# A change to a kernel

A Trainium2 kernel in raw Bass. Each change is traced through the code before it is run; then its result is given, and at the end why.

## The inputs

From the reference program:

~~~python
D_MODEL = 1024
BATCH = 1
SEQ = 256
DEPTH = 1
MIX_WIDTH = D_MODEL
SGU_GROUPS = 4
SGU_CH = D_MODEL // 8
SGU_WIDTH = SGU_GROUPS * SGU_CH
CHUNK = 128
DIFF_HEADS = 4
DIFF_QK_DIM = D_MODEL // 16
DIFF_V_DIM = 2 * DIFF_QK_DIM
DIFF_QK_WIDTH = DIFF_HEADS * 2 * DIFF_QK_DIM
DIFF_WIDTH = DIFF_HEADS * DIFF_V_DIM
Q_BLOCK = 128
IN_WIDTH = 2 * SGU_WIDTH + 2 * DIFF_QK_WIDTH + DIFF_WIDTH
MEM_LEN = 256
MEM_HEADS = 4
MEM_HEAD_DIM = D_MODEL // MEM_HEADS
MEM_WIDTH = MEM_HEADS * MEM_HEAD_DIM
N_GROUPS = 4
EXPERTS_PER_GROUP = 8
N_EXPERTS = N_GROUPS * EXPERTS_PER_GROUP
TOP_K = 2
D_EXPERT = D_MODEL // 2
EXPERT_BLOCK = 128
RMS_EPS = 1e-6
LN_EPS = 1e-5
DEPTH_2 = 2
N_A_LAYERS = (DEPTH_2 + 1) // 2
N_B_LAYERS = DEPTH_2 - N_A_LAYERS
HEAD_DIM = 64
MEM_WIDTH_2 = MEM_HEADS * HEAD_DIM
PRIMARY_WIDTH = D_MODEL - MEM_WIDTH_2
B_HEADS = PRIMARY_WIDTH // HEAD_DIM
CONV_CH = PRIMARY_WIDTH
CONV_WIDTH = 31
D_FF = 256 * ((8 * D_MODEL // 3 + 255) // 256)
MOBA_BLOCK = 256
def setup_inputs(seed=0):
    out = dict(first_inputs(seed))
    for name, value in second_inputs(seed + 1).items():
        if name != "x":
            out[name + "_2"] = value
    return out
def setup_inputs(seed=0):
    import zlib
    import numpy as np
    out = dict(_drawn_inputs(seed))
    spreads = {}
    factors = {'sgu_ln_b': 4.055,
     'lambda_k1': 4.47,
     'lambda_q2': 4.519,
     'norm_xq': 2.751,
     'norm_mem': 3.775,
     'b_router_group': 18.62,
     'b_router_expert': 7.278,
     'ffn1_norm_g_2': 8.0,
     'mix_norm_g_2': 8.0,
     'mem_norm_g_2': 8.0,
     'mem_q_norm_g_2': 8.0,
     'mem_k_norm_g_2': 8.0,
     'ffn2_norm_g_2': 8.0,
     'a_dw_bias_2': 33.752,
     'a_ln_g_2': 64.0,
     'a_ln_b_2': 64.0,
     'kv_norm_g_2': 36.081,
     'k_norm_g_2': 33.023,
     'b_q_norm_g_2': 40.185}
    for name, (base, spread) in spreads.items():
        noise = np.random.default_rng([zlib.crc32(name.encode()), seed]).standard_normal(out[name].shape)
        drawn = base * np.exp(spread * noise) if base else spread * noise
        out[name] = __import__('jax').numpy.asarray(drawn.astype(out[name].dtype))
    for name, factor in factors.items():
        out[name] = (out[name] * factor).astype(out[name].dtype)
    return out
~~~

## The kernel

This version passes the check below. Parts that the changes do not touch are left out, as marked.

~~~python
from contextlib import ExitStack
import concourse.bass as bass
import numpy as np
from concourse import mybir
P = 128
F32 = mybir.dt.float32
F32R = mybir.dt.float32r
BF16 = mybir.dt.bfloat16
I32 = mybir.dt.int32
U32 = mybir.dt.uint32
ALU = mybir.AluOpType
ACT = mybir.ActivationFunctionType
AX = mybir.AxisListType.X
TOK = 256
TT = TOK // P
D = 1024
KT = D // P
CW = 256
# ... lines 19 to 21 left out
D_FF = 2816
PAIRS = D_FF // CW
# ... lines 24 to 26 left out
EG = 4
# ... lines 28 to 33 left out
CAUSAL_W = 384
C_ID, C_ONES, C_BLK, C_ROT, C_LT, C_TRIL, C_ND, C_CAUSAL, C_SLOT, C_GRP, C_THR, C_FREQ, C_END = (
# ... lines 36 to 42 left out
    for half in (0, 64):
# ... lines 44 to 57 left out
    for half in (0, 64):
        c[half:half + 16, C_FREQ] = np.tile(freq, 2)
    return c
G_MIX, G_XQ, G_MEM, G_FFN1, G_MIX2, G_MEM2, G_FFN2, G_KV, G_LNG, G_LNB, G_DWB, G_SGUB, G_A = (
    0, 8, 16, 24, 40, 56, 72, 88, 96, 102, 108, 114, 118)
CONV_TAPS, CONV_TILES = 31, 6
TAP_GROUPS = [(j, 4) for j in range(0, CONV_TAPS, 4)]
PE_TAPS = 12
TAP_GROUPS += [(j, 2) for j in range(0, PE_TAPS, 4)]
DW_ROWS = CONV_TAPS * CONV_TILES
G_DW, G_HEAD = 128, 128 + DW_ROWS
G_END = G_HEAD + 6
HG_MQ, HG_MK, HG_K, HG_Q = 0, 2, 4, 5
# ... lines 71 to 107 left out
def build(nc, ins, consts, out):
# ... lines 109 to 112 left out
    ffn_starts = [starts[f"ffn{i}"] for i in range(4)]
    in_ffn = {c for s in ffn_starts for c in range(s, s + 3 * PAIRS)}
    with ExitStack() as ctx:
# ... lines 116 to 119 left out
        ps = [ctx.enter_context(nc.psum_tensor(f"bank{i}", [P, 512], F32)) for i in range(8)]
# ... lines 121 to 133 left out
        xhi = [x[:, :, 0, :] for x in x_both]
# ... lines 135 to 142 left out
        cst = sb("cst", [P, C_END])
# ... lines 144 to 156 left out
        before = cst[:, C_LT:C_LT + P]
# ... lines 158 to 202 left out
        nmax, psum_e, rsum = take(8), take(8), take(8)
# ... lines 204 to 214 left out
        half_rstd, kv_rstd, kv_sq, query_sq = take(2), take(2), take(2), take(2)
# ... lines 216 to 231 left out
        chunk_used = sem("chunk_used")
        evac_a, evac_v = sem("evac_a"), sem("evac_v")
        ss_ready, ms_ready, rt_ready, xn_ready = [sem(n) for n in ("ss_ready", "ms_ready", "rt_ready", "xn_ready")]
        tr_done, xhi_ready, xlo_ready = sem("tr_done"), sem("xhi_ready"), sem("xlo_ready")
        s_full, nm_ready, e_ready, p_ready, t_done, pt_ready, o_done, o_hi, o_evac = [sem(n) for n in (
# ... lines 237 to 245 left out
        h_ready = sem("h_ready")
        outer_half = sem("outer_half")
# ... lines 248 to 251 left out
        ffn_half, h_tile = sem("ffn_half"), sem("h_tile")
# ... lines 253 to 270 left out
        moe_done, out_done = sem("moe_done"), sem("out_done")
# ... lines 272 to 279 left out
        last_mix = starts["ffn2"] + 3 * PAIRS
        act_evac = set(range(0, 4)) | set(range(22, 26)) | set(range(last_mix, last_mix + 10))
        evac_count, seen = {}, {"a": 0, "v": 0}
        for c in linear:
            e = "a" if c in act_evac else "v"
            seen[e] += 1
# ... lines 286 to 291 stand in the diff
            a, col, kind = plan[c]
            if kind == "cols":
# ... lines 294 to 299 left out
        def gain_col(gain, k):
            return ffn_gain[:, k:k + 1] if gain == "ffn" else cols[:, gain + k:gain + k + 1]
# ... lines 302 to 311 left out
        def prob_slot(u):
            if u >= 8 and u % 4 < 2:
                return xn[:, 0, 512 * (u % 4):512 * (u % 4) + 512]
            return prob[:, u % 2, :]
        def gate_sums(q):
            return FT * q if q < 1 else FT * (2 * q - 1)
        def stat_cols(u, tt=None):
            s = 2 * (u % 2 if u < 8 else u % 4)
            return slice(s, s + 2) if tt is None else slice(s + tt, s + tt + 1)
        def slot_free(u):
            return u // 2 if u < 8 else max(4, u - 7)
# ... lines 323 to 327 left out
        def fill_bank(fill):
            if fill // 4 == KV_TURN:
                return ps[fill % 4]
            if fill // 4 == MIXED_TURN:
                return ps[4 + (fill + 2) % 4]
            return ps[4 + fill % 4 if fill // 4 in WIDE_TURNS else 6 + fill % 2]
# ... lines 334 to 339 left out
        def _(sp):
# ... lines 341 to 352 left out
            def load_expert(x, parity, slot, sem_):
                a = ins[("w_gate", "w_up", "w_down")[slot // 2]][0].rearrange("e (p k) n -> p e (k n)", p=P)
                dst = expert_pair(parity, slot).rearrange("p (o s) n -> p o (s n)", o=1)
# ... lines 356 to 382 left out
            sp.wait_ge(main["y_full"], 2 * EXPERTS)
            sp.wait_ge(extra_ready, 1)
            extra = sp.value_load(extra_i[0:1, 0:1], min_val=0, max_val=MAX_ROUNDS - 1)
            with sp.If(extra > 0):
                with sp.Fori(0, extra) as r:
                    with sp.Fori(0, EXPERTS) as x:
                        sp.wait_ge(over["spread"], EXPERTS * r + x + 1)
                        for slot in (0, 2, 4):
                            load_expert(x, 1, slot, over_in)
            for i in range(2):
                sp.wait_ge(m2_kv, 1 + i)
                load_chunk(moe_at + 4 + i)
            c = moe_at + RAW
            while c < n_chunks:
                if c - RAW in ffn_starts:
                    s = c - RAW
                    gate, up, down = (plan[s + j][0] for j in range(3))
                    with sp.Fori(1, PAIRS // 2) as i:
                        for j in range(RAW):
                            sp.wait_ge(lo_ready, s + 6 * i + (j - RAW + 1))
# ... lines 403 to 406 left out
                                src = down.rearrange("(k p) n -> p k n", p=P)[:, bass.ds(4 * i + 2 * half, 2), :]
                            sp.dma_start(chunk_slot(s + j, "cols" if j % 3 < 2 else "rows"), src).then_inc(raw_in[(s + j) % RAW], 16)
# ... lines 409 to 417 stand in the diff
            pool.dma_start(rows_b, taps[0:P]).then_inc(in_taps, 16)
            pool.dma_start(rows_c[0:DW_ROWS - P, :], taps[P:DW_ROWS]).then_inc(in_taps, 16)
# ... lines 420 to 437 left out
            pool.wait_ge(h_ready, 1)
# ... lines 439 to 442 left out
            pool.wait_ge(s_full, 12)
            pool.dma_start(mem2_a, ins["mem_2"][0].rearrange("(t p) d -> p t d", p=P)).then_inc(in_mem2, 16)
            pool.wait_ge(hlo_ready, 2)
            for g, (j0, tile) in enumerate(TAP_GROUPS):
# ... lines 447 to 449 left out
                for t in range(2):
                    first = G_DW + 6 * j0 + tile + t
                    dst = diag[:, 8 * (g % 2):8 * (g % 2) + 8, :].rearrange("p (j t) c -> p j t c", t=2)[:, 0:taps_n, t, :]
# ... lines 453 to 457 left out
        def _(pe):
            n = {"turn": 0, "fresh": 0, "unit": 0, "head": 0, "out": 0, "hs": 0, "rot": 0}
            def split_product(dst, a_hi, a_lo, b_hi, b_lo, first, last):
                pe.matmul(dst, a_hi, b_hi, start=first, stop=False, skip_group_check=True)
                pe.matmul(dst, a_lo, b_hi, start=False, stop=False, skip_group_check=True)
# ... lines 463 to 488 stand in the diff
            def keep_busy(times, bank):
# ... lines 490 to 497 stand in the diff
                hi = whi[:, s, :].rearrange("p (k n) -> p k n", k=KT)
                lo = wlo[:, s, :].rearrange("p (k n) -> p k n", k=KT)
                for tt in range(TT):
                    for k in range(KT):
                        x_part(k, fresh and tt == 0)
                        mm = split_product(bank[:, tt * CW:tt * CW + CW], xhi[x][:, k, tt * P:tt * P + P],
                                           xlo[x][:, k, tt * P:tt * P + P], hi[:, k, :], lo[:, k, :], k == 0, k == KT - 1)
                mm.then_inc(chunk_used, 1)
            def linear_cols(c, x, fresh=False):
# ... lines 507 to 510 left out
                for j in range(2):
                    for k in range(KT):
                        x_part(k, fresh and j == 0)
                        mm = split_product(bank[:, j * TOK:j * TOK + TOK], hi[:, k, j * P:j * P + P],
                                           lo[:, k, j * P:j * P + P], xhi[x][:, k, :], xlo[x][:, k, :], k == 0, k == KT - 1)
                mm.then_inc(chunk_used, 1)
            def start_linear(c):
                pe.wait_ge(lo_ready, c + 1)
                at = linear.index(c)
                if at >= 4:
# ... lines 521 to 527 stand in the diff
                for c in linear[at - 4:at]:
                    e, count = evac_count[c]
                    pe.wait_ge(evac_a if e == "a" else evac_v, count)
            def linear_outer(c0, i, kp, x, tiles_ready=None, tts=range(TT)):
# ... lines 532 to 536 left out
                for j in range(2):
                    k = 2 * kp + j
                    if tiles_ready is not None:
                        pe.wait_ge(tiles_ready, k + 1)
                    for tt in tts:
                        for half in range(2):
# ... lines 543 to 550 stand in the diff
                u = n["unit"]
                if u >= 2:
                    pe.wait_ge(e_ready, u - 1)
                for cols_, pairs in parts:
                    for i, (q, k) in enumerate(pairs):
                        mm = pe.matmul(ps[4 + u % 2][:, cols_], q, k, start=i == 0, stop=i == len(pairs) - 1,
                                       skip_group_check=True)
                mm.then_inc(s_full, 1)
# ... lines 559 to 561 left out
            def turn_probs(p, blocks):
# ... lines 563 to 568 left out
                mm.then_inc(t_done, 1)
# ... lines 570 to 868 left out
            def attend(heads, beside=None):
                first, unit = n["head"], n["unit"]
# ... lines 871 to 881 left out
            def tap_group(g):
                j0, tile = TAP_GROUPS[g]
                last = min(CONV_TAPS if tile == 4 else PE_TAPS, CONV_TAPS) - 1
                pe.wait_ge(diag_ready, g + 1)
                for j in range(j0, min(j0 + 4, CONV_TAPS)):
                    for t in range(2):
# ... lines 888 to 894 stand in the diff
                        pe.matmul(ps[bank][:, :], zeros[:, 0:P], zeros[:, :], start=True, stop=False, skip_group_check=True)
                def gate_or_up(slot, j, bank, fresh):
                    hi = whi[:, slot, :].rearrange("p (k n) -> p k n", k=KT)[:, :, j * P:j * P + P]
                    lo = wlo[:, slot, :].rearrange("p (k n) -> p k n", k=KT)[:, :, j * P:j * P + P]
                    for k in range(KT):
                        x_part(k, fresh)
# ... lines 901 to 905 left out
                def pair(i, phase, last, first=False):
                    cb = s + 3 * i
                    keys = last and before_last is not None
# ... lines 909 to 914 stand in the diff
                    gate_or_up(up, 0, ps[6], False).then_inc(up0_done, 1)
                    if first:
# ... lines 917 to 921 left out
                    gate_or_up(gate, 1, ps[5], False).then_inc(chunk_used, 1)
# ... lines 923 to 926 left out
                    gate_or_up(up, 1, ps[7], False).then_inc(chunk_used, 1)
# ... lines 928 to 934 left out
                    for j in range(2):
                        pe.wait_ge(hlo_ready, 2 * i + (b + j + 1))
                        for tt in range(TT):
                            for half in range(2):
# ... lines 939 to 946 stand in the diff
                if q >= 1:
                    pair(0, s % SPLIT, False, True)
                with pe.Fori(int(q >= 1), PAIRS - 1) as i:
                    pair(i, s % SPLIT, False)
                if before_last is not None:
# ... lines 952 to 976 left out
            pe.wait_ge(evac_v, evac_count[c0 + 5][1])
# ... lines 978 to 984 left out
            pe.wait_ge(evac_v, evac_count[c0 + 6][1])
            pe.matmul(tap_bank[2][:, :], zeros[:, 0:P], zeros[:, :], start=True, stop=False, skip_group_check=True)
            attend([memory_head(0, head) for head in range(4)], taps_beside)
            for i, (sem_, count) in enumerate(((tap_done, 2 * CONV_TAPS), (conv_ready, 1), (conv_ready, 2))):
# ... lines 989 to 998 left out
            mm.then_inc(csum_done, 1)
            linear_outer(c0 + 7, 0, 3, 1, tts=(1,))
# ... lines 1001 to 1014 stand in the diff
                pe.wait_ge(sq_ready, hs + i + 1)
# ... lines 1016 to 1021 left out
            def rotated(i):
                pe.wait_ge(evac_a, evac_count[c0 + i][1])
# ... lines 1024 to 1046 left out
            def beside_heads(step):
# ... lines 1048 to 1050 left out
                if step == 2:
                    linear_rows(c0 + 8, 1)
                    pe.wait_ge(hn_ready, hs + 1)
                    pe.wait_ge(evac_a, evac_count[c0 + 7][1])
# ... lines 1055 to 1058 left out
                if step == 6:
                    pe.wait_ge(evac_a, evac_count[c0 + 8][1])
# ... lines 1061 to 1064 left out
            pe.wait_ge(o_evac, n["out"])
            start_outer(c0 + 10)
# ... lines 1067 to 1073 stand in the diff
            n = {"warm": 0, "chunk": 0, "norm": 0, "turn": 0, "unit": 0, "head": 0, "ohi": 0, "hs": 0}
            def round_chunk(c):
                act.wait_ge(raw_in[c % RAW], landed(c))
                if c >= SPLIT:
                    act.wait_ge(chunk_used, c - SPLIT + 1)
                act.activation(whi[:, c % SPLIT, :], raw[:, c % RAW, :], ACT.Copy).then_inc(hi_ready, 1)
# ... lines 1080 to 1086 left out
            def row_stats(src, ready=None):
                i = n["norm"]
                warm(ACT.Sqrt)
                if n["turn"]:
                    act.wait_ge(tr_done, n["turn"])
                for tt in range(TT):
                    if ready is not None:
                        act.wait_ge(*ready[tt])
                    act.activation(xn[:, tt, :], src[:, tt, :], ACT.Square,
                                   accum_out=sumsq[:, tt:tt + 1]).then_inc(ss_ready, 1)
                act.wait_ge(ms_ready, i + 1)
                act.activation(root, meansq, ACT.Sqrt).then_inc(rt_ready, 1)
                n["norm"] += 1
            def unscaled_stats(ready, x, gain):
                i = n["norm"]
                warm(ACT.Sqrt)
                act.wait_ge(*ready[0])
                act.activation(xn[:, 0, :], h[:, 0, :], ACT.Square, accum_out=sumsq[:, 0:1]).then_inc(ss_ready, 1)
                split_turned(x, gain)
                act.wait_ge(*ready[1])
                act.activation(xn[:, 1, :], h[:, 1, :], ACT.Square, accum_out=sumsq[:, 1:2]).then_inc(ss_ready, 1)
                act.wait_ge(ms_ready, i + 1)
                act.activation(root, meansq, ACT.Sqrt).then_inc(rt_ready, 1)
                n["norm"] += 1
            def split_turned(x, gain, kps=range(KT // 2)):
                for kp in kps:
                    fill = n["turn"]
# ... lines 1114 to 1122 stand in the diff
                act.wait_ge(nm_ready, u + 1)
                if in_bank:
                    act.wait_ge(t_done, slot_free(u))
                if width == CAUSAL_W:
                    parts = (slice(0, P), slice(P, CAUSAL_W))
                else:
                    parts = (slice(0, TOK), slice(TOK, 2 * TOK))
                for tt, cols_ in enumerate(parts):
                    ins_ = act.activation(prob_slot(u)[:, cols_], src[:, cols_], ACT.Exp, scale=scale,
                                          bias=nmax[:, stat_cols(u, tt)], accum_out=psum_e[:, stat_cols(u, tt)])
                ins_.then_inc(e_ready, 1)
                n["unit"] += 1
            def copy_probs(width):
                hd = n["head"]
                act.wait_ge(t_done, hd + 1)
                if hd >= 2:
                    act.wait_ge(o_done, hd - 1)
                act.activation(prob_t[:, hd % 2, 0:width], turned_bank(hd)[:, 0:width], ACT.Copy).then_inc(pt_ready, 1)
                n["head"] += 1
            def out_hi(x, k0, tiles, heads):
                act.wait_ge(o_done, heads)
                act.activation(xhi[x][:, k0:k0 + tiles, :], out_bank(heads - 1)[:, 0:tiles * TOK].rearrange("p (a b) -> p a b", a=tiles),
                               ACT.Copy).then_inc(o_hi, 1)
# ... lines 1146 to 1148 left out
            def used(c):
                act.wait_ge(chunk_used, c + 1)
# ... lines 1151 to 1171 left out
            for c in range(10):
                round_to(c + 3)
                if c < 4:
                    used(c)
                    dst = (u_a if c < 2 else v_a)[:, :, (c % 2) * CW:(c % 2) * CW + CW]
# ... lines 1177 to 1195 left out
                    exps(CAUSAL_W, prob[:, n["unit"] % 2, :], 2.0 ** (-8.0 * (hd + 1) / 4), False)
# ... lines 1197 to 1302 left out
            with act.If(extra > 0):
                with act.Fori(0, extra) as r:
                    with act.Fori(0, EXPERTS) as x:
                        step = EXPERTS * r + x + 1
                        act.wait_ge(over["fill"], step)
                        for k in range(KT):
                            act.activation(xg[:, k, 0:SLOTS], ps[5][:, SLOTS * k:SLOTS * k + SLOTS], ACT.Copy,
                                           scale=ffn_gain[:, k:k + 1])
# ... lines 1311 to 1318 left out
            def swiglu(q, before_last=None, beside_first=None):
                s = ffn_starts[q]
                warm(ACT.Silu)
                round_to(s + 3)
                if beside_first is not None:
                    beside_first()
                if q >= 1:
                    act.wait_ge(row_made, q)
                    act.activation(scale_row, ps[7][:, 0:TOK], ACT.Copy).then_inc(row_ready, 1)
                sums = 1 if q < 1 else 2
                def gate_and_up(i):
                    for j in range(2):
                        if j == 0:
                            act.wait_ge(gate0_done, i + (PAIRS * q + 1))
                        else:
                            act.wait_ge(chunk_used, 3 * i + (s + 1))
                        act.activation(f_silu[:, j, :], ps[4 + j][:, TOK:2 * TOK], ACT.Copy).then_inc(gate_part, 1)
                        act.wait_ge(gsum_ready, 2 * sums * i + (gate_sums(q) + sums * (j + 1)))
                        act.activation(f_silu[:, j, :], f_silu[:, j, :], ACT.Silu).then_inc(silu_ready, 1)
                        if j == 0:
                            act.wait_ge(up0_done, i + (PAIRS * q + 1))
                        else:
                            act.wait_ge(chunk_used, 3 * i + (s + 2))
                        act.activation(f_prod[:, j, :], ps[6 + j][:, TOK:2 * TOK], ACT.Copy).then_inc(up_part, 1)
                with act.Fori(0, PAIRS // 2) as it:
                    for half in range(2):
                        gate_and_up(2 * it + half)
                        for j in range(3):
                            c0_ = s + 3 * half + 3 + j
                            act.wait_ge(raw_in[c0_ % RAW], 16 * it + landed(c0_))
                            act.wait_ge(chunk_used, 6 * it + (c0_ - SPLIT + 1))
                            act.activation(whi[:, c0_ % SPLIT, :], raw[:, c0_ % RAW, :], ACT.Copy).then_inc(hi_ready, 1)
                n["chunk"] = s + 3 * PAIRS
                if before_last is not None:
                    before_last()
                gate_and_up(PAIRS - 1)
                round_to(s + 3 * PAIRS + 2)
            def mem2_keys():
                for layer in range(2):
                    act.wait_ge(m2_back, layer + 1)
                    for j in range(2):
                        ins_ = act.activation(k2_t[layer][:, j, :], ps[6 + layer][:, j * TOK:j * TOK + TOK], ACT.Copy,
                                              scale=cols[:, G_HEAD + HG_MK + layer:G_HEAD + HG_MK + layer + 1])
                    ins_.then_inc(m2_k, 1)
            row_stats(h, ((h_tile, 1), (h_ready, 3)))
            mem2_out()
            split_turned(1, G_FFN1)
# ... lines 1366 to 1372 stand in the diff
                round_to(c0 + 2 * i + 4)
                used(c0 + 2 * i + 1)
# ... lines 1375 to 1380 left out
            def attend(widths, x, tiles, beside=None):
                first = n["head"]
                warm(ACT.Exp)
# ... lines 1384 to 1390 stand in the diff
                        beside(s)
                    if 2 <= s < len(widths) + 2:
                        copy_probs(widths[s - 2])
                    if s >= 5 and s % 2:
                        out_hi(x, tiles[(s - 5) // 2], 1, first + s - 3)
# ... lines 1396 to 1398 left out
            act.activation(prob[:, 0, 0:TOK], ps[6][:, 0:TOK], ACT.Copy, scale=1.0 / 768).then_inc(cmu_ready, 1)
# ... lines 1400 to 1405 left out
            for ct in range(CONV_TILES + 1):
                if ct < CONV_TILES:
                    act.wait_ge(cn_ready, ct + 1)
                    act.activation(conv_sq[:, ct, :], conv_out[:, ct, :], ACT.Silu, scale=cols[:, G_LNG + ct:G_LNG + ct + 1],
                                   bias=cols[:, G_LNB + ct:G_LNB + ct + 1]).then_inc(csilu_ready, 1)
                if ct >= 1:
                    act.wait_ge(csilu_ready, ct)
                    act.activation(xhi[1][:, ct - 1, :], conv_sq[:, ct - 1, :], ACT.Copy).then_inc(chi_ready, 1)
# ... lines 1414 to 1422 stand in the diff
                used(c0 + i)
                if i >= 2:
                    act.wait_ge(hs_done, hs + i - 1)
                act.activation(qk_sq[i % 2], linear_bank(c0 + i)[:, :], ACT.Square).then_inc(sq_ready, 1)
                act.activation(dst, bank_rows(c0 + i), ACT.Copy,
                               scale=cols[:, G_HEAD + gain:G_HEAD + gain + 1]).then_inc(evac_a, 1)
# ... lines 1429 to 1432 left out
            def values(i):
                used(c0 + 7 + i)
                for tt in range(TT):
                    ins_ = act.activation(vb_a[:, tt, i * CW:i * CW + CW], bank_rows(c0 + 7 + i)[:, tt, :], ACT.Copy,
                                          scale=kv_rstd[:, tt:tt + 1])
# ... lines 1438 to 1463 left out
        def _(dve):
            n = {"chunk": 0, "norm": 0, "turn": 0, "unit": 0, "head": 0, "out": 0, "hs": 0, "rot": 0, "link": 0, "outer": 0}
            def link(ins_):
                n["link"] += 1
                ins_.then_inc(v_link, 1)
                dve.wait_ge(v_link, n["link"])
# ... lines 1470 to 1473 left out
            def split_to(c):
                while n["chunk"] < min(c, n_chunks) and not (n["chunk"] == moe_at and not n.get("moe")):
                    split_chunk(n["chunk"])
                    n["chunk"] += 1
            def row_scale():
                i = n["norm"]
                dve.wait_ge(ss_ready, 2 * i + 2)
                dve.tensor_scalar(meansq, sumsq, 1.0 / D, RMS_EPS, ALU.mult, ALU.add).then_inc(ms_ready, 1)
# ... lines 1482 to 1490 left out
                for tt in range(TT):
                    dve.tensor_scalar(xn[:, tt, :], src[:, tt, :], rstd[:, tt:tt + 1], None, ALU.mult).then_inc(xn_ready, 1)
# ... lines 1493 to 1508 stand in the diff
            def used(c):
                dve.wait_ge(chunk_used, c + 1)
            def copy_out(c, dst):
                used(c)
                dve.tensor_copy(dst, bank_rows(c)).then_inc(evac_v, 1)
# ... lines 1514 to 1522 stand in the diff
                dve.wait_ge(evac_v, evac_count[c0 + 3][1])
                dve.tensor_copy(bn2[:, 0:1], rstd[:, 0:1]).then_inc(h_ready, 1)
            def causal_max(bias, mult, slope):
                u = n["unit"]
                slot, nm = prob_slot(u), nmax[:, stat_cols(u)]
                dve.wait_ge(s_full, u + 1)
                if slot_free(u):
                    dve.wait_ge(t_done, slot_free(u))
# ... lines 1531 to 1540 stand in the diff
                u = n["unit"]
                dve.wait_ge(s_full, u + 1)
                nm = nmax[:, stat_cols(u)]
                link(dve.tensor_reduce(nm, ps[4 + u % 2][:, :].rearrange("p (t n) -> p t n", t=2), AX, ALU.max, negate=True))
                dve.tensor_scalar(nm, nm, scale, None, ALU.mult).then_inc(nm_ready, 1)
# ... lines 1546 to 1832 left out
            def expert_group(g, last):
                dve.wait_ge(main["sel"], g + 1)
                for tt in range(TT):
                    one = sel[:, tt, :].rearrange("p (e s) -> p e s", e=EG)
                    share = wgt[:, tt, bass.ds(g * EG, EG)].unsqueeze(2).broadcast_to([P, EG, SLOTS])
                    for rep in range(4):
                        dst = selw[:, tt, :].rearrange("p (e r s) -> p e r s", e=EG, r=4)[:, :, rep, :]
# ... lines 1840 to 1878 left out
            for tt in range(TT):
                for half in range(2):
                    dst = h[:, tt, half * 512:half * 512 + 512]
# ... lines 1882 to 1891 left out
            def swiglu(q, beside_first=None):
# ... lines 1893 to 1904 left out
                def hidden_tile(i, j):
                    dve.wait_ge(up_part, 2 * i + (b + j + 1))
                    dve.tensor_tensor(f_prod[:, j, :], f_prod[:, j, :], ps[6 + j][:, 0:TOK], ALU.add).then_inc(usum_ready, 1)
# ... lines 1908 to 1926 left out
                                              whi[:, c0_ % SPLIT, :].bitcast(F32), ALU.subtract).then_inc(lo_ready, 1)
                n["chunk"] = s + 3 * PAIRS
# ... lines 1929 to 1944 stand in the diff
            for layer in range(2):
                rows_ = k2_t[layer]
                link(dve.tensor_tensor(prob[:, layer, :].rearrange("p (t n) -> p t n", t=2), rows_, rows_, ALU.mult))
                ins_ = dve.tensor_reduce(kss[:, 8 * layer:8 * layer + 8], prob[:, layer, :].rearrange("p (g d) -> p g d", d=64),
                                         AX, ALU.add)
            link(ins_)
            dve.tensor_scalar(kms, kss, 1.0 / 64, RMS_EPS, ALU.mult, ALU.add).then_inc(m2_ms, 1)
# ... lines 1952 to 1954 left out
            for layer in range(2):
                for t in range(TT):
                    rows_ = k2_t[layer][:, t, :].rearrange("p (g d) -> p g d", d=64)
                    scale = krs[:, 8 * layer + 4 * t:8 * layer + 4 * t + 4].unsqueeze(2).broadcast_to([P, 4, 64])
# ... lines 1959 to 1980 left out
            for i in range(3):
# ... lines 1982 to 1989 left out
                dve.tensor_copy(bn2[:, 0:1], rstd[:, 0:1]).then_inc(evac_v, 1)
                dve.tensor_copy(bn2[:, 2:3], rstd[:, 0:1]).then_inc(evac_v, 1)
            split_to(c0 + 9)
            tap(8)
            head_norm(c0 + 6, qm_t[0], HG_MQ)
            def attend(widths, x, tiles, beside=None):
                unit, head = n["unit"], n["unit"] - 4
# ... lines 1997 to 2003 stand in the diff
                        probs(unit + s - 1, widths[s - 1])
                    if s >= 5 and s % 2:
                        out_lo(x, tiles[(s - 5) // 2], 1, head + s - 4)
                    if beside is not None:
# ... lines 2008 to 2017 left out
            dve.tensor_tensor(conv_out[:, 2:4, :], conv_out[:, 2:4, :],
                              linear_bank(c0 + 6)[:, :].rearrange("p (t n) -> p t n", t=2), ALU.add).then_inc(conv_ready, 1)
# ... lines 2020 to 2024 left out
            dve.tensor_scalar(prob[:, 1, 0:TOK], ps[7][:, 0:TOK], 1.0 / 768, RMS_EPS, ALU.mult, ALU.add).then_inc(cms_ready, 1)
# ... lines 2026 to 2033 left out
            split_to(c0 + 13)
            add_to_h(c0 + 7)
            split_turned(0, G_FFN2)
            row_scale()
# ... lines 2038 to 2043 stand in the diff
            dve.scalar_tensor_tensor(kv_sq, rstd, 1.0 / 64, rstd, ALU.mult, ALU.mult)
            swiglu(2, beside_first=lambda: split_turned(1, G_KV))
            split_turned(0, G_MIX2 + 8)
# ... lines 2047 to 2049 left out
            def token_means(i):
                scale = (query_sq, kv_sq)[i % 2]
# ... lines 2052 to 2056 left out
            def token_scales(i):
                scale = (rstd, kv_rstd)[i % 2]
# ... lines 2059 to 2132 left out
~~~

## The check

Each version is built for the chip and then run in the instruction-level simulator with its race detector on. The run must end, and the outputs must be finite and agree with the reference within bounds. A version can fail by a data race, a semaphore race, a deadlock, NaN or inf, wrong values, a read of memory that it has not written, or a refusal by the build. The simulator fills memory that was never written with NaN and refuses most reads of bytes that still belong to an earlier tile.

## Change 1, to the kernel above

~~~diff
--- before.py
+++ after.py
@@ -286,6 +286,10 @@
             evac_count[c] = (e, seen[e])
         def added(c0):
             return (evac_v, evac_count[c0 + 1][1]), (evac_v, evac_count[c0 + 3][1])
+        def banks_added(c0):
+            return tuple((evac_v, evac_count[c0 + i][1]) for i in range(4))
+        def updated(q):
+            return tuple((h_tile, 4 * q + (2 + i)) for i in range(4))
         def linear_bank(c):
             return ps[linear.index(c) % 4]
         def chunk_source(c):
@@ -409,9 +413,10 @@
                     c = s + 6 * (PAIRS // 2)
                 load_chunk(c)
                 c += 1
-            sp.wait_ge(h_ready, 9)
-            sp.dma_start(out[0].rearrange("(t p) d -> p t d", p=P), h[:, :, :]).then_inc(out_done, 16)
-            sp.wait_ge(out_done, 16)
+            for tt in range(TT):
+                sp.wait_ge(h_tile, 15 + 2 * tt)
+                sp.dma_start(out[0][tt * P:tt * P + P, :], h[:, tt, :]).then_inc(out_done, 16)
+            sp.wait_ge(out_done, 32)
         @block.gpsimd
         def _(pool):
             taps = ins["a_dw_kernel_2"][0].rearrange("j o (k p) -> (j o k) p", p=P)
@@ -463,26 +468,38 @@
                 return pe.matmul(dst, a_hi, b_lo, start=False, stop=last, skip_group_check=True)
             def turn(src, gained=True, kp0=0, fills=KT // 2):
                 first = n["turn"]
-                half_ready = gained if isinstance(gained[0], tuple) else ((gained[0], max(gained[1] - 1, 1)), gained)
+                quarters = isinstance(gained[0], tuple)
+                half_ready = gained if quarters else ((gained[0], max(gained[1] - 1, 1)), gained)
                 def tiles(i, tt):
                     for kk in range(2):
                         k = 2 * (kp0 + i) + kk
                         mm = pe.transpose(fill_bank(first + i)[:, kk * TOK + tt * P:kk * TOK + tt * P + P],
                                           src[:, tt, k * P:k * P + P], ident)
                     return mm
-                pe.wait_ge(*half_ready[0])
+                if not quarters:
+                    pe.wait_ge(*half_ready[0])
                 ahead = min(fills, 4 if first // 4 in WIDE_TURNS + (KV_TURN,) else 2)
                 if first // 4 != KV_TURN:
                     n["fresh"] = first + fills - KT // 2
                     if first:
-                        pe.wait_ge(xlo_ready, first)
+                        pe.wait_ge(xlo_ready, 2 * first)
+                if quarters:
+                    for half in range(2):
+                        for tt in range(TT):
+                            pe.wait_ge(*half_ready[2 * tt + half])
+                            for i in range(2 * half, 2 * half + 2):
+                                mm = tiles(i, tt)
+                                if tt == TT - 1:
+                                    mm.then_inc(tr_done, 1)
+                    n["turn"] += fills
+                    return
                 for i in range(ahead):
                     tiles(i, 0)
                 pe.wait_ge(*half_ready[1])
                 for i in range(ahead):
                     tiles(i, 1).then_inc(tr_done, 1)
                 for i in range(ahead, fills):
-                    pe.wait_ge(xlo_ready, first + i - 1)
+                    pe.wait_ge(xlo_ready, 2 * (first + i - 1))
                     tiles(i, 0)
                     tiles(i, 1).then_inc(tr_done, 1)
                 n["turn"] += fills
@@ -490,8 +507,8 @@
                 for _ in range(times):
                     pe.matmul(bank[:, :], zeros[:, 0:P], zeros[:, :], start=True, stop=True, skip_group_check=True)
             def x_part(k, fresh):
-                if fresh and k % 2 == 0:
-                    pe.wait_ge(xlo_ready, n["fresh"] + k // 2 + 1)
+                if fresh:
+                    pe.wait_ge(xlo_ready, 2 * n["fresh"] + k + 1)
             def linear_rows(c, x, fresh=False):
                 bank, s = linear_bank(c), c % SPLIT
                 start_linear(c)
@@ -521,7 +538,7 @@
                     e, count = evac_count[linear[at - 4]]
                     pe.wait_ge(evac_a if e == "a" else evac_v, count)
             def x_ready():
-                pe.wait_ge(xlo_ready, n["turn"])
+                pe.wait_ge(xlo_ready, 2 * n["turn"])
             def start_outer(c0):
                 pe.wait_ge(lo_ready, c0 + 1)
                 at = linear.index(c0)
@@ -543,8 +560,8 @@
                             mm = split_product(linear_bank(c0 + 2 * tt + half)[:, :], xhi[x][:, k, tt * P:tt * P + P],
                                                xlo[x][:, k, tt * P:tt * P + P], hi[:, j, half * 512:half * 512 + 512],
                                                lo[:, j, half * 512:half * 512 + 512], i == 0 and j == 0, i == 3 and j == 1)
-                        if i == 3 and j == 1 and tt == 0:
-                            mm.then_inc(outer_half, 1)
+                            if i == 3 and j == 1 and 2 * tt + half < 3:
+                                mm.then_inc(outer_half, 1)
                 if TT - 1 in tts:
                     mm.then_inc(chunk_used, 1)
             def scores(parts):
@@ -888,7 +905,7 @@
                         mm = pe.matmul(tap_bank[tile][:, t * TOK:t * TOK + TOK], diag[:, 8 * (g % 2) + 2 * (j % 4) + t, :],
                                        conv_in[:, tile + t, j:j + TOK], start=False, stop=j == last, skip_group_check=True)
                 mm.then_inc(diag_used, 1)
-            def swiglu(q, x, before_last=None, late_clear=False):
+            def swiglu(q, x, before_last=None, late_clear=False, beside_gate=None):
                 s, b = ffn_starts[q], FT * q
                 def clear():
                     for bank in range(4):
@@ -909,6 +926,8 @@
                     gate, up = phase % SPLIT, (phase + 1) % SPLIT
                     pe.wait_ge(lo_ready, cb + 1)
                     gate_or_up(gate, 0, ps[4], True).then_inc(gate0_done, 1)
+                    if first and beside_gate is not None:
+                        beside_gate()
                     pe.wait_ge(lo_ready, cb + 2)
                     if keys:
                         pe.wait_ge(m2_k, 1)
@@ -939,8 +958,8 @@
                                 mm = split_product(ps[2 * tt + half][:, :], hh_hi[:, j, tt * P:tt * P + P],
                                                    hh_lo[:, j, tt * P:tt * P + P], hi[:, j, half * 512:half * 512 + 512],
                                                    lo[:, j, half * 512:half * 512 + 512], False, last and j == 1)
-                            if last and j == 1 and tt == 0:
-                                mm.then_inc(ffn_half, 1)
+                                if last and j == 1 and 2 * tt + half < 3:
+                                    mm.then_inc(ffn_half, 1)
                     mm.then_inc(chunk_used, 1)
                 if not late_clear:
                     clear()
@@ -1001,14 +1020,13 @@
             for i in range(3):
                 linear_outer(c0 + 7, 1 + i, i, 1, clo_ready)
             keep_busy(2, ps[5])
-            turn(h, added(c0 + 7))
+            turn(h, banks_added(c0 + 7))
             swiglu(1, 0)
             keep_busy(2, ps[7])
-            turn(h, ((h_tile, 3), (h_ready, 6)))
-            turn(h, ((h_tile, 3), (h_ready, 6)))
-            swiglu(2, 0, late_clear=True)
+            turn(h, updated(1))
+            swiglu(2, 0, late_clear=True, beside_gate=lambda: turn(h, updated(1)))
             keep_busy(2, ps[7])
-            turn(h, ((h_tile, 4), (h_ready, 7)))
+            turn(h, updated(2))
             c0 = ffn_starts[2] + 3 * PAIRS
             hs = n["hs"]
             def token_sums(i):
@@ -1067,7 +1085,7 @@
             for i in range(4):
                 linear_outer(c0 + 10, i, i, 0)
             keep_busy(2, ps[5])
-            turn(h, added(c0 + 10))
+            turn(h, banks_added(c0 + 10))
             swiglu(3, 1)
         @block.scalar
         def _(act):
@@ -1114,9 +1132,8 @@
                     act.wait_ge(tr_done, fill + 1)
                     for kk in range(2):
                         k = 2 * kp + kk
-                        ins_ = act.activation(xhi[x][:, k, :], fill_bank(fill)[:, kk * TOK:kk * TOK + TOK], ACT.Copy,
-                                              scale=1.0 if gain is None else gain_col(gain, k))
-                    ins_.then_inc(xhi_ready, 1)
+                        act.activation(xhi[x][:, k, :], fill_bank(fill)[:, kk * TOK:kk * TOK + TOK], ACT.Copy,
+                                       scale=1.0 if gain is None else gain_col(gain, k)).then_inc(xhi_ready, 1)
                     n["turn"] += 1
             def exps(width, src, scale, in_bank):
                 u = n["unit"]
@@ -1366,7 +1383,7 @@
             act.wait_ge(m2_ms, 1)
             act.activation(krt, kms, ACT.Sqrt).then_inc(m2_root, 1)
             swiglu(0, mem2_keys)
-            row_stats(h, ((h_tile, 2), (h_ready, 4)))
+            row_stats(h, (updated(0)[1], updated(0)[3]))
             split_turned(0, G_MIX2)
             c0 = ffn_starts[0] + 3 * PAIRS
             for i in range(3):
@@ -1384,7 +1401,7 @@
                 for s in range(len(widths) + 4):
                     if s < len(widths):
                         if widths[s] == CAUSAL_W:
-                            exps(CAUSAL_W, prob_slot(n["unit"]), 1.0, False)
+                            exps(CAUSAL_W, prob_slot(n["unit"]), -1.0, False)
                         else:
                             full_exps(0.125)
                     if beside is not None:
@@ -1414,9 +1431,9 @@
             round_to(c0 + 13)
             unscaled_stats(added(c0 + 7), 0, G_FFN2)
             swiglu(1)
-            unscaled_stats(((h_tile, 3), (h_ready, 6)), 0, G_FFN1 + 8)
+            unscaled_stats((updated(1)[1], updated(1)[3]), 0, G_FFN1 + 8)
             swiglu(2, beside_first=lambda: split_turned(1, G_KV))
-            unscaled_stats(((h_tile, 4), (h_ready, 7)), 0, G_MIX2 + 8)
+            unscaled_stats((updated(2)[1], updated(2)[3]), 0, G_MIX2 + 8)
             c0 = ffn_starts[2] + 3 * PAIRS
             hs = n["hs"]
             def query_or_key(i, dst, gain):
@@ -1493,16 +1510,16 @@
             def split_turned(x, gain, kps=range(KT // 2)):
                 for kp in kps:
                     fill = n["turn"]
-                    dve.wait_ge(xhi_ready, fill + 1)
                     for kk in range(2):
                         k = 2 * kp + kk
+                        dve.wait_ge(xhi_ready, 2 * fill + kk + 1)
                         src = fill_bank(fill)[:, kk * TOK:kk * TOK + TOK]
                         if gain is None:
                             ins_ = dve.tensor_tensor(xlo[x][:, k, :], src, xhi[x][:, k, :].bitcast(F32), ALU.subtract)
                         else:
                             ins_ = dve.scalar_tensor_tensor(xlo[x][:, k, :], src, gain_col(gain, k),
                                                             xhi[x][:, k, :].bitcast(F32), ALU.mult, ALU.subtract)
-                    ins_.then_inc(xlo_ready, 1)
+                        ins_.then_inc(xlo_ready, 1)
                     n["turn"] += 1
             def bank_rows(c):
                 return linear_bank(c)[:, :].rearrange("p (t n) -> p t n", t=2)
@@ -1514,9 +1531,9 @@
             def add_to_h(c0):
                 n["outer"] += 1
                 for i in range(4):
-                    if i == 0:
-                        dve.wait_ge(outer_half, n["outer"])
-                    if i == 2:
+                    if i < 3:
+                        dve.wait_ge(outer_half, 3 * n["outer"] + (i - 2))
+                    else:
                         used(c0 + 3)
                     dst = h[:, i // 2, i % 2 * 512:i % 2 * 512 + 512]
                     dve.tensor_tensor(dst, dst, linear_bank(c0 + i)[:, :], ALU.add).then_inc(evac_v, 1)
@@ -1531,10 +1548,18 @@
                 link(dve.scalar_tensor_tensor(slot[:, 0:CAUSAL_W], ps[4 + u % 2][:, 0:CAUSAL_W], mult, bias,
                                               ALU.mult, ALU.add))
                 dve.tensor_reduce(nm[:, 0:1], slot[:, 0:P], AX, ALU.max, negate=True)
-                ins_ = dve.tensor_reduce(nm[:, 1:2], slot[:, P:CAUSAL_W], AX, ALU.max, negate=True)
-                if slope != 1.0:
-                    link(ins_)
-                    ins_ = dve.tensor_scalar(nm, nm, slope, None, ALU.mult)
+                link(dve.tensor_reduce(nm[:, 1:2], slot[:, P:CAUSAL_W], AX, ALU.max, negate=True))
+                dve.tensor_scalar(nm, nm, slope, None, ALU.mult).then_inc(nm_ready, 1)
+                n["unit"] += 1
+            def negated_max(bias, mult):
+                u = n["unit"]
+                slot, nm = prob_slot(u), nmax[:, stat_cols(u)]
+                dve.wait_ge(s_full, u + 1)
+                if slot_free(u):
+                    dve.wait_ge(t_done, slot_free(u))
+                for tt, cols_ in enumerate((slice(0, P), slice(P, CAUSAL_W))):
+                    ins_ = dve.tensor_tensor_reduce(slot[:, cols_], ps[4 + u % 2][:, cols_], bias[:, cols_], -mult, 3.0e38,
+                                                    ALU.add, ALU.min, nm[:, tt:tt + 1])
                 ins_.then_inc(nm_ready, 1)
                 n["unit"] += 1
             def full_max(scale):
@@ -1929,16 +1954,15 @@
                 hidden(PAIRS - 1)
                 split_to(s + 3 * PAIRS + 1)
                 for tt in range(TT):
-                    if tt == 0:
-                        dve.wait_ge(ffn_half, q + 1)
-                    else:
-                        dve.wait_ge(chunk_used, s + 3 * PAIRS)
                     for half in range(2):
+                        if 2 * tt + half < 3:
+                            dve.wait_ge(ffn_half, 3 * q + (2 * tt + half + 1))
+                        else:
+                            dve.wait_ge(chunk_used, s + 3 * PAIRS)
                         dst = h[:, tt, half * 512:half * 512 + 512]
-                        ins_ = dve.scalar_tensor_tensor(dst, ps[2 * tt + half][:, :],
-                                                        0.5 if q < 1 else half_rstd[:, tt:tt + 1], dst, ALU.mult, ALU.add)
-                    ins_.then_inc(h_tile if tt == 0 else h_ready, 1)
-                dve.wait_ge(h_ready, (4, 6, 7, 9)[q])
+                        dve.scalar_tensor_tensor(dst, ps[2 * tt + half][:, :], 0.5 if q < 1 else half_rstd[:, tt:tt + 1], dst,
+                                                 ALU.mult, ALU.add).then_inc(h_tile, 1)
+                dve.wait_ge(h_tile, 4 * q + 5)
             normed_rows(h)
             split_turned(1, G_FFN1)
             dve.wait_ge(m2_evac, EXPERTS // EG + 3)
@@ -1997,7 +2021,7 @@
                 for s in range(len(widths) + 4):
                     if s < len(widths):
                         if widths[s] == CAUSAL_W:
-                            causal_max(cst[:, C_CAUSAL:C_CAUSAL + CAUSAL_W], 0.125, 1.0)
+                            negated_max(cst[:, C_CAUSAL:C_CAUSAL + CAUSAL_W], 0.125)
                         else:
                             full_max(0.125)
                     if 1 <= s < len(widths) + 1:
@@ -2038,6 +2062,7 @@
             diagonal_scales()
             swiglu(1)
             split_turned(0, G_FFN1 + 8)
+            split_to(ffn_starts[2] + 2)
             row_scale()
             diagonal_scales()
             dve.tensor_copy(kv_rstd, rstd)
~~~

### Trace

1. Hunks in the diff's order.
- Helpers `banks_added` (four `evac_v` counts) and `updated(q)` (`h_tile` 4q+2..4q+5).
- Output store: two DMAs, `h_tile` 15 and 17, `out_done` 32.
- `turn`: a four-tuple path of quarter transposes; waits on `xlo_ready` doubled.
- `x_part`: one wait per k; `x_ready` doubled.
- `linear_outer`: `outer_half` three times. `swiglu` on PE: `beside_gate`, `ffn_half` three times.
- PE calls: the four-tuples; the KV turn moves behind the first gate product of `swiglu(2)`.
- ACT: `xhi_ready` once per k; `row_stats` and `unscaled_stats` waits on `h_tile`; causal exp scale -1.0.
- DVE: `xlo_ready` once per k; `add_to_h` and the final adds wait per bank; `negated_max` replaces `causal_max` in `attend`; an extra `split_to(ffn_starts[2] + 2)`.

2. `h_tile`: the first row_stats waits for 1, so it stands at 1 before `swiglu(0)`. Each swiglu adds 4. q=0 gives 2..5, q=1 gives 6..9, q=2 gives 10..13, q=3 gives 14..17. `updated(1)` is 6,7,8,9 in order (tt0 h0, tt0 h1, tt1 h0, tt1 h1). The store waits for 15 (both halves of tt 0) and 17. `out_done` reaches 32 and only that full value is waited for. `h_ready` no longer gets the four swiglu increments; the printed waits left are 1 and 3, which come earlier. Waits in left-out lines cannot be checked.

3. `ffn_half`: banks 0,1,2 increment, bank 3 uses `chunk_used`. q=0: DVE waits 1,2,3; q=3: 10,11,12. PE matmuls complete in program order, so each count names its bank. `outer_half`: n=1 gives 3+(0-2)=1, then 2, 3; n=2 gives 4,5,6. The increment needs `i == 3`, which the printed call `linear_outer(c0 + 7, 1 + i, i, ...)` reaches with i=2, and the later loop reaches at i=3. Both agree.

4. `xhi_ready`/`xlo_ready` doubled: fill f, kk: ACT brings `xhi_ready` to 2f+kk+1 and DVE waits for exactly that. `turn` before reuse: 2*first. In the two-bank path, fill i reuses the bank of fill i-2, whose end is 2*(first+i-1). These sums are right. `x_part(k)` waits for 2*fresh+k+1, which covers xhi and xlo of tile k. So the data operands are ready for k=0 as well as k=7.

5. The quarter path: half 0 waits indices 0 and 2, half 1 waits 1 and 3; tiles i=0,1 read columns 0..511 of h, i=2,3 read 512..1023. Each matches the half of h that was added. The four fills are written with no intermediate `xlo_ready`, so they need four distinct banks. `fill_bank` gives these for a wide turn (4..7), for KV (0..3) and for the mixed turn (6,7,4,5). The values of `WIDE_TURNS` are left out. Were such a turn narrow, fills 2 and 3 would overwrite banks 6 and 7 with nothing waiting on the readers.

6. KV turn in banks 0..3: can it hit an accumulator bank DVE still reads? The preceding turn has already waited for `h_tile` 9, so all four adds are done. `late_clear=True` keeps the zeroing matmuls behind. The turn also leaves `n["fresh"]` alone, so the loop's gate waits keep the right base.

7. Deadlock in `swiglu(2)`? PE needs `lo_ready` s+1, given by DVE's `split_to(s + 3 * PAIRS + 1)` at the end of `swiglu(1)`; ACT rounded up to s+2 there. The gate needs the FFN1 tiles, split before either engine asks for the KV turn. Then PE transposes, ACT `beside_first` proceeds, DVE follows. `lo_ready` s+2 comes from the new `split_to`, before DVE waits on `ss_ready`. No cycle forms.

8. Who still reads the gate's bank when the gate begins? In `swiglu(1)` the first product is `gate_or_up(gate, 0, ps[4], True)`, and its k=0 is guarded by `x_part(0)`: now `xlo_ready` 2*first+1. Before, the k=0 wait was first+1, one increment per fill, meaning both kk of fill 0 had been read by ACT and DVE.
For a wide turn `fill_bank(first)` is `ps[4 + 0]`, the same bank. Fill 0 holds kk=0 in columns 0..255 and kk=1 in columns 256..511. The new sequence:
 - ACT reads ps[4] columns 0..255, `xhi_ready` 2f+1.
 - DVE reads the same columns, `xlo_ready` 2f+1.
 - PE passes `x_part(0)` and starts writing ps[4].
 - ACT's kk=1 copy and DVE's kk=1 subtract, both on ps[4] columns 256..511, have no edge to PE before `xlo_ready` 2f+2, which PE waits for only at k=1.

9. Does another wait close this? PE's neighbours are `clear()` on banks 0..3 and `pe.wait_ge(lo_ready, cb + 1)`. DVE's `lo_ready` for that chunk comes from a split not ordered after the kk=1 read; ACT's `round_to(c0 + 13)` comes before its stats. Nothing printed orders it. Does the write touch the same bytes? The matmul lines are left out, but the gate's results are taken from both `ps[4 + j][:, TOK:2 * TOK]` (ACT) and, by the matching sums, the lower half. Even disjoint columns collide: the Trainium skill's PSUM page says two engines in one bank and quadrant at once raise a collision. The data is also lost, since kk=1 of the turned tile is overwritten.

10. Can the turn's kind rescue it? Wide: fill 0 is in ps[4], the race above. Mixed: fill 2 is in ps[4], worse. Narrow: step 5's overwrite. KV: banks 0..3, but that is the turn after the one feeding the gate. `swiglu(2)` and `swiglu(3)` repeat the pattern.

11. `negated_max`: (s+bias)*-0.125 with a min accumulator gives -max, and exp with scale -1.0 and that bias is consistent if the scale follows the add. DVE takes one PSUM input and one SBUF input, which is legal. The bias is now also scaled, harmless for a large mask. The argument semantics are not printed, so a residual doubt stays, and it lies later in the run.

12. Ranking: the ps[4] conflict is structural and precedes the causal attention of the second mix. The doubled counts and the deadlock check close. The forecast is a PSUM data race between PE's first gate matmul and the second-half reads of fill 0.

Verdict before the run: it fails with a data race (chance of passing: 13 in 100).

### Result

The version failed with a data race.

~~~text
PsumBankConflict: PSUM bank conflict (core 0): DVE READ(bank6) and the earlier Activation READ(bank6) both use PSUM bank 6, partitions 0-31, and nothing orders them: the earlier instruction is Activation instruction #19 and engine DVE is only synchronized with Activation instructions through #18.
Prior Instruction I-6434 : ACT Activation out=[dt.float32r@x0_set+512:[[4096, 128], [1, 256]]] in=[dt.float32@bank6_set+256:[[512, 128], [1, 256]], 0, dt.float32@cols_set+1:[[320, 128], [1, 1]], 0] func=ActivationFunctionType.Copy  update:S[xhi_ready]++1
Current Instruction I-7878 : DVE TensorScalarPtr wait:S[xhi_ready]>=1 out=[dt.float32r@x0_set+256:[[4096, 128], [1, 256]]] in=[dt.float32@bank6_set:[[512, 128], [1, 256]], dt.float32@cols_set:[[320, 128], [1, 1]], dt.float32@x0_set:[[4096, 128], [1, 256]]] op0=AluOpType.mult reverse0=False op1=AluOpType.subtract reverse1=False apply_transpose=False is_tensor_scalar_addr=False is_scalar_tensor_tensor=True is_tensor_tensor_scan=False negate_second_output=False  update:S[xlo_ready]++1
~~~

## Trying a fix

The message pairs ACT I-6434, instruction #19, reading bank6+256 with gain cols+1 (kk=1), and DVE I-7878, reading bank6 from 0 with gain cols+0 (kk=0). DVE waits for `xhi_ready` 1, which covers ACT only through #18. The change made `xhi_ready` count each k and DVE wait for `2 * fill + kk + 1`; disjoint columns still share a bank. Step 4 passed these sums. DVE must wait for `2 * fill + 2` before its first read; ACT's next fill lies in another bank. Delaying ACT instead would interleave the engines needlessly. The same slip stands in `x_part(0)`, as step 8 found: a wide turn's fill 0 shares ps[4] with the gate, so k=0 must wait for both of its `xlo_ready` increments.

~~~diff
--- before.py
+++ after.py
@@ -509,5 +509,5 @@
             def x_part(k, fresh):
                 if fresh:
-                    pe.wait_ge(xlo_ready, 2 * n["fresh"] + k + 1)
+                    pe.wait_ge(xlo_ready, 2 * n["fresh"] + max(k, 1) + 1)
             def linear_rows(c, x, fresh=False):
                 bank, s = linear_bank(c), c % SPLIT
@@ -1511,7 +1511,7 @@
                 for kp in kps:
                     fill = n["turn"]
+                    dve.wait_ge(xhi_ready, 2 * fill + 2)
                     for kk in range(2):
                         k = 2 * kp + kk
-                        dve.wait_ge(xhi_ready, 2 * fill + kk + 1)
                         src = fill_bank(fill)[:, kk * TOK:kk * TOK + TOK]
                         if gain is None:
~~~

DVE reads a fill's bank only after both ACT copies, and PE's first product starts only after both DVE reads of fill 0. ACT's two copies of a fill follow one `tr_done` wait with no wait between them, so no new cycle appears, and totals stay two per fill. Left-out `WIDE_TURNS` values and the argument order of `tensor_tensor_reduce` remain the risks: a later bank conflict or wrong values could have been hidden. Passing is more likely than not. Chance of passing: 75 in 100.

The patched version passed the check.

The patched version passes, which confirms that the wait for `2 * fill + 2` cures the reported conflict in the simulator; it was not run on a chip. The patch gives up DVE's subtract of kk=0 beside ACT's copy of kk=1. The `x_part` hunk was never run alone, so its race is not proven: it rests on the left-out `WIDE_TURNS`. It also delays a fresh `linear_rows`, whose output banks 0..3 lie apart from a wide or narrow turn's.

## Why change 1 failed

The rule goes by bank and 32-partition quadrant, not by column: the Trainium skill's PSUM page has ScalarE and VectorE reads of one bank and quadrant collide, reads against reads included. Before the change, one `xhi_ready` increment per fill, after kk=1, kept DVE out until ACT had left the bank.

On trn2 the kernel would fail on the chip as well where the reads overlap in time: the page measures such reads, at disjoint columns too, raising `PSUM_COLLISION`, and has the colliding readers mostly get wrong data. This kernel was not run on a chip.

The trace in hindsight. The class was right, but by another pair of accesses. Steps 8 and 9 blame PE writing ps[4] in `swiglu(1)`; the run stopped at two reads by ACT and DVE, at the first fill.

Step 4 had the deciding counts and judged "These sums are right", testing readiness of data and PE's reuse of a bank, but not whether ACT was still in the bank when DVE began to read it. Step 12 is false in "The doubled counts and the deadlock check close": the doubled `xhi_ready` count lets DVE into ACT's bank well before `swiglu(1)`.

The PE race is likely a second real one, but no run showed it. The patched version closes it for a wide turn, since `x_part(0)` now waits for `2 * n["fresh"] + 2`. That version keeps the quarter transposes and `negated_max`, so the doubts of steps 5 and 11 close for the simulator.

To carry over. When a handoff between two of PE, ACT and DVE is split into parts of one PSUM bank, check that every access by one engine is ordered, before or after, with every access by the other to the same bank and quadrant, even if both only read and the columns are disjoint.
